# A change to a kernel

A Trainium2 kernel in raw Bass. Each change is traced through the code before it is run; then its result is given, and at the end why.

## The inputs

From the reference program:

~~~python
D_MODEL = 1024
BATCH = 1
SEQ = 512
DEPTH = 2
DEC_BATCH = 8
DEC_SEQ = 4
PAST_LEN = 2048
PAGE_SIZE = 128
F32 = jnp.float32
BRANCH_WIDTH = D_MODEL // 2
N_BRANCH = 4
A_HEAD_DIM = 64
A_HEADS = BRANCH_WIDTH // A_HEAD_DIM
A_KV_HEADS = A_HEADS // 2
IDX_HEADS = 8
IDX_DIM = 64
TOPK_MAX = 256
Q_BLOCK = 128
R_HEADS = 4
R_DK = BRANCH_WIDTH // R_HEADS
R_DV = BRANCH_WIDTH // R_HEADS
R_CHUNK = 128
ROPE_BASE = 10000.0
H_HEADS = 4
H_DK = 128
H_DV = BRANCH_WIDTH // H_HEADS
H_CHUNK = 64
MIN_FORGET = 1e-30
M_HEAD_DIM = 64
M_HEADS = BRANCH_WIDTH // M_HEAD_DIM
M_INNER = M_HEADS * M_HEAD_DIM
M_GROUPS = 2
M_STATE = 128
M_CONV = 4
M_CHUNK = 128
M_CONV_DIM = M_INNER + 2 * M_GROUPS * M_STATE
D_FF = -(-8 * D_MODEL // (3 * 256)) * 256
RMS_EPS = 1e-6
GN_EPS = 1e-6
MASK_VALUE = -1e30
SPLIT_POINTS = tuple(sum(SPLIT_SIZES[:i + 1]) for i in range(len(SPLIT_SIZES) - 1))
D_IN = sum(SPLIT_SIZES)
kernel_name = 'hybrid_dsa_retnet_hgrn2_mamba2_step'
~~~

The reference program's inputs, by name, type and shape:

~~~text
x_prompt: float32 [1, 512, 1024]
x_sample: float32 [8, 4, 1024]
cache_k: float32 [2, 160, 128, 4, 64]
cache_v: float32 [2, 160, 128, 4, 64]
cache_kidx: float32 [2, 160, 128, 64]
state_ret: float32 [2, 8, 4, 128, 128]
state_hgrn: float32 [2, 8, 4, 128, 128]
state_ssm: float32 [2, 8, 8, 64, 128]
state_conv: float32 [2, 8, 3, 1024]
page_table: int32 [8, 16]
norm1_g: float32 [2, 1024]
w_in: float32 [2, 1024, 11344]
q_norm_g: float32 [2, 64]
k_norm_g: float32 [2, 64]
lb_param: float32 [2, 512]
hgrn_norm_g: float32 [2, 128]
A_log: float32 [2, 8]
dt_bias: float32 [2, 8]
D_skip: float32 [2, 8]
conv_w: float32 [2, 4, 1024]
conv_b: float32 [2, 1024]
ssm_norm_g: float32 [2, 512]
w_branch: float32 [2, 4, 512, 1024]
w_out: float32 [2, 1024, 1024]
norm2_g: float32 [2, 1024]
w_gu: float32 [2, 1024, 5632]
w_down: float32 [2, 2816, 1024]
~~~

## The kernel

This version passes the check below. Parts that the changes do not touch are left out, as marked.

~~~python
from contextlib import ExitStack
import numpy as np
import concourse.bass as bass
from concourse import mybir
ALU = mybir.AluOpType
ACT = mybir.ActivationFunctionType
F32 = mybir.dt.float32
I32 = mybir.dt.int32
AX = mybir.AxisListType.X
P = 128
DM = 1024
SEQ = 512
# ... lines 13 to 17 left out
T = SEQ + NS
# ... lines 19 to 22 left out
KC = DM // P
DFF = 2816
FC = DFF // P
# ... lines 26 to 35 left out
for _n, _w in (("ident", 128), ("ones", 128), ("after", 128), ("tri", 128), ("lv_sum", 7 * 128), ("tri_s", 32), ("after_s", 32),
# ... lines 37 to 42 left out
AN = 17840
def constants():
# ... lines 45 to 52 left out
    put("ones", np.ones((P, P)))
# ... lines 54 to 109 left out
HALF = T // 2
LN_EXP = "natural_log_exp_and_others"
LAYER_SEMS = ("proj_ready", "taken_act", "taken_dve", "weights_in0", "weights_in1", "dve_step", "act_step",
              "merged", "spilled0", "spilled1", "spilled2", "spilled3", "h_ready", "next_tile_in", "ret_stored", "hgrn_stored", "ssm_stored", "x_saved", "x_back", "x_left_back", "q_in",
              "pe_left", "act_left", "dve_left", "pool_left", "sp_left")
ENGINES = ("pe", "act", "dve", "pool", "sp")
def trunk(nc, inp, out):
    es = ExitStack()
    with es:
        sems, stage_sems, stage_stack, group = {}, {}, [None], [None]
        group_sems = {}
        def S(name):
            if name in LAYER_SEMS:
                if name not in sems:
                    sems[name] = es.enter_context(nc.semaphore(name))
                return sems[name]
            if group[0] is not None:
                own, lent = group_sems[group[0]], group_sems.get({"d": "a", "f": "b"}.get(group[0]), {})
                if name not in own:
                    own[name] = list(lent.values())[len(own)] if len(own) < len(lent) else es.enter_context(nc.semaphore(name))
                return own[name]
            if name not in stage_sems:
                stage_sems[name] = stage_stack[0].enter_context(nc.semaphore(name))
            return stage_sems[name]
# ... lines 134 to 139 left out
                    def _(sp):
                        for sem in stage_sems.values():
                            sp.sem_clear(sem)
# ... lines 143 to 185 left out
        xT_ = sb("xT", KC * T)
        hT_ = sb("hT", KC * T)
        brT_ = sb("branchT", 16 * T)
        ring_ = sb("ring", 2 * KC * 512)
# ... lines 190 to 195 left out
        arena = sb("arena", AN)
# ... lines 197 to 200 left out
        ps = [es.enter_context(nc.psum_tensor(f"ps{i}", [P, 512], F32)) for i in range(8)]
        xT = xT_[:, :].rearrange("p (c t) -> p c t", c=KC)
        hT = hT_[:, :].rearrange("p (c t) -> p c t", c=KC)
        brT = brT_[:, :].rearrange("p (c t) -> p c t", c=16)
# ... lines 205 to 207 left out
        ident, ones, tri, after = K("ident"), K("ones"), K("tri"), K("after")
        eps = K("eps")
        sg = arena[:, AN - 4 * T:AN].rearrange("p (c t) -> p c t", c=4)
        gates = (sg, xT[:, 4:8, :])
        merge_tmp = arena[:, AN - 5 * T:AN - 4 * T].rearrange("p (i t) -> p i t", i=2)
        mg = arena[:, AN - 13 * T:AN - 5 * T].rearrange("p (c t) -> p c t", c=8)
        ANB = AN - 13 * T
        class Arena:
            def __init__(self, t, at=0, end=None):
                self.t, self.at, self.end = t, at, end
            def take(self, *dims):
                n = int(np.prod(dims))
                a = self.t[:, self.at:self.at + n]
                self.at += n
                assert self.end is None or self.at <= self.end, self.at
                if len(dims) == 1:
                    return a
                names = "abcd"[:len(dims)]
                return a.rearrange(f"p ({' '.join(names)}) -> p {' '.join(names)}",
                                   **{x: d for x, d in zip(names, dims)})
        pa = Arena(par, 0, 2112)
        g1, g2 = pa.take(KC), pa.take(KC)
# ... lines 230 to 255 left out
        jobs += [(f"gu{i}", i, 512) for i in range(11)]
        jobs += [(f"dn{m}", m, 256) for m in range(8)]
# ... lines 258 to 260 left out
        def slot3(j):
            return slot[j % 2].rearrange("p (c n) -> p c n", c=KC)
        def stream(sp, upto, l):
            for j in range(issued[0], min(upto, len(jobs))):
                name, at, w = jobs[j]
                if j >= 2:
                    before = jobs[j - 2][0]
                    if before[:2] in ("wo", "gu", "dn"):
                        m = int(before[2:])
                        pair = {"wo": 2 * m + 1, "gu": 4 + 2 * m + 1, "dn": 26 + m}[before[:2]]
                        sp.wait_ge(S("product_done"), ff_order[0][pair, 4])
# ... lines 272 to 278 left out
                elif name[:2] == "wo":
                    src = inp["w_out"][lay].rearrange("o (c p) n -> p (o c) n", p=P)[:, :, at * 512:at * 512 + 512]
                    sp.dma_start(dst, src).then_inc(S(f"weights_in{j % 2}"), 16)
                elif name[:2] == "gu":
# ... lines 283 to 286 left out
                elif name[:2] == "dn":
# ... lines 288 to 291 left out
                elif name == "ikiw":
# ... lines 293 to 299 left out
        def arrived(pe, j):
            n = sum(32 if jobs[i][0] == "ikiw" or jobs[i][0][:2] == "gu" else 16 for i in range(j % 2, j + 1, 2))
# ... lines 302 to 306 left out
        for name, _, _ in jobs:
            if name[:2] in ("wo", "gu", "dn"):
                continue
            if name[:2] in ("ga", "wb", "iq", "xb", "c0"):
                by = "dve" if name[:2] == "wb" else "act"
                table += [(name, False, dc * P, half, 4 if name[:2] == "wb" else KC, by) for dc in range(4) for half in range(2)]
            else:
                table += [(name, True, tt, 0, KC, "act") for tt in range(5)]
# ... lines 315 to 321 left out
        for k, row in enumerate(table):
            b = min(spare.get(row[0], (6, 7)), key=lambda i: last_use[i])
# ... lines 324 to 337 left out
        def product(pe, k, c):
# ... lines 339 to 346 left out
            if k == 0:
                pe.wait_ge(S("h_ready"), c + 1)
            bank = ps[bank_of[k]]
            if natural:
                t0, m = tiles[at]
                w = jobs[j][2]
                if in_strips(k):
                    for x in range(4):
                        mm = pe.matmul(bank[x * NS:x * NS + NS, 0:P], hT[:, c, t0:t0 + m], slot3(j)[:, c, x * P:x * P + P],
                                       start=(c == 0), stop=(c == kn - 1))
                else:
                    mm = pe.matmul(bank[0:m, 0:w], hT[:, c, t0:t0 + m], slot3(j)[:, c, 0:w], start=(c == 0), stop=(c == kn - 1))
            else:
                if name[:2] == "wb":
                    src = brT[:, 4 * jobs[j][1][0] + c, half * HALF:half * HALF + HALF]
                else:
                    src = hT[:, c, half * HALF:half * HALF + HALF]
                mm = pe.matmul(bank[:, 0:HALF], slot3(j)[:, c, at:at + P], src, start=(c == 0), stop=(c == kn - 1))
# ... lines 365 to 367 left out
        def take_act(act, k):
# ... lines 369 to 373 left out
            t = slice(half * HALF, half * HALF + HALF)
# ... lines 375 to 379 left out
            elif name == "akv" and in_strips(k):
# ... lines 381 to 383 left out
            elif name == "aq":
                ins = act.activation(keep_at["qn"][0:m, at, :], bank[0:m, :], ACT.Copy)
            elif name == "akv":
                act.activation(keep_at["kn"][0:m, at, :], bank[0:m, 0:256], ACT.Copy)
                ins = act.activation(keep_at["vn"][0:m, at, :], bank[0:m, 256:512], ACT.Copy)
            elif name == "iq":
                ins = act.activation(keep_at["iqT"][:, at // P, t], bank[:, 0:HALF], ACT.Copy)
            elif name == "ikiw":
# ... lines 392 to 395 left out
            elif name[:4] == "gate":
# ... lines 397 to 399 left out
                ins = act.activation(dst[:, at // P, t], bank[:, 0:HALF], ACT.Copy)
# ... lines 401 to 406 left out
            else:
# ... lines 408 to 411 left out
                if name[:3] == "xbc":
                    c = 4 * int(name[3]) + at // P
                    ins = act.activation(st[:, 0:HALF], bank[:, 0:HALF], ACT.Copy)
                    dst, src = (spill_x[c * P:c * P + P, t], st[:, 0:HALF])
                elif name == "c0":
                    ins = act.activation(st[:, 0:HALF], bank[:, 0:HALF], ACT.Silu)
                    dst, src = (spill_q[at:at + P, t], st[:, 0:HALF])
# ... lines 419 to 448 left out
        def take_dve(dve, k):
# ... lines 450 to 454 left out
            t = slice(half * HALF, half * HALF + HALF)
            if name[:2] == "wb":
# ... lines 457 to 460 left out
                if n == 0:
                    dve.tensor_tensor(dst, bank[:, 0:HALF], gate, ALU.mult).then_inc(S("taken_dve"), 1)
                else:
                    tm = merge_tmp[:, k % 2, :]
                    dve.tensor_tensor(tm, bank[:, 0:HALF], gate, ALU.mult).then_inc(S("taken_dve"), 1)
# ... lines 466 to 509 left out
        def prologue():
            ar = Arena(arena, 0, AN)
            xnat = ar.take(5, DM)
            with nc.Block() as block:
                @block.sync
                def _(sp):
                    sp.dma_start(cst[:, :], inp["consts"]).then_inc(S("consts_in"), 16)
                    sp.dma_start(xnat[:, 0:4, :], inp["x_prompt"].rearrange("o (t p) d -> p (o t) d", p=P)).then_inc(S("x_in"), 16)
                    sp.dma_start(xnat[0:NS, 4, :], inp["x_sample"].rearrange("b t d -> (b t) d")).then_inc(S("x_in"), 16)
                    with nc.allow_non_contiguous_dma(reason="page numbers, four pages to a chunk"):
                        for pg in range(4):
                            src = inp["page_table"].rearrange("(o b) (c g) -> g o (b c)", o=1, g=4)[pg]
                            sp.dma_start(rows_at[pg * 32:pg * 32 + 32, :], src.broadcast_to([32, NB * 4])).then_inc(S("pages_in"), 16)
                    sp.dma_start(lbt[:, :], inp["lb_param"].rearrange("(o l) n -> o (l n)", o=1).broadcast_to([P, 2 * 512])).then_inc(S("lb_in"), 16)
                    sp.wait_ge(S("x_in"), 32)
                @block.tensor
                def _(pe):
                    pe.wait_ge(S("consts_in"), 16)
                    pe.wait_ge(S("x_in"), 32)
                    for c in range(KC):
                        if c >= 2:
                            pe.wait_ge(S("x_taken"), c - 1)
                        for tt, (t0, m) in enumerate(tiles):
                            dst = ps[c % 2][:, t0:t0 + m] if m == P else ps[2 + c % 2][:, 0:m]
                            mm = pe.transpose(dst, xnat[0:m, tt, c * P:c * P + P], ident[0:m, 0:m])
                        mm.then_inc(S("x_turned"), 1)
                @block.scalar
                def _(act):
                    for c in range(KC):
                        act.wait_ge(S("x_turned"), c + 1)
                        act.activation(xT[:, c, 0:SEQ], ps[c % 2][:, :], ACT.Copy)
                        act.activation(xT[:, c, SEQ:T], ps[2 + c % 2][:, 0:NS], ACT.Copy).then_inc(S("x_taken"), 1)
                    act.wait_ge(S("lb_shifted"), 1)
                    act.activation(lbt[:, :], lbt[:, :], ACT.Exp).then_inc(S("lb_exp"), 1)
# ... lines 544 to 565 left out
            def _(sp):
                sp.sem_clear(S("dve_step"))
        vch.n = 0
        rstd = brT_[:, 0:T]
        def rms_dve(dve, gain, with_params, l):
            for c in range(KC):
                dve.tensor_tensor(hT[:, c, :], xT[:, c, :], xT[:, c, :], ALU.mult).then_inc(S("sq_ready1"), 1)
# ... lines 573 to 577 left out
            for c in range(KC):
                dve.scalar_tensor_tensor(hT[:, c, :], xT[:, c, :], gain[:, c:c + 1], rstd, ALU.mult, ALU.mult).then_inc(S("h_ready"), 1)
        def rms_pe(pe):
            for c in range(KC):
                pe.wait_ge(S("sq_ready1"), c + 1)
                for half in range(2):
                    mm = pe.matmul(ps[half][:, 0:HALF], ones, hT[:, c, half * HALF:half * HALF + HALF], start=(c == 0), stop=(c == KC - 1))
            mm.then_inc(S("sq_summed1"), 1)
        def rms_act(act, nth):
            act.preload_act_table_set("natural_log")
            act.wait_ge(S(f"sq_summed{nth}"), 1)
            act.activation(rstd[:, 0:HALF], ps[0][:, 0:HALF], ACT.Ln, bias=eps, scale=1.0 / DM)
            ach.link(act, act.activation(rstd[:, HALF:T], ps[1][:, 0:HALF], ACT.Ln, bias=eps, scale=1.0 / DM))
            act.activation(rstd, rstd, ACT.Exp, scale=-0.5).then_inc(S(f"rstd_ready{nth}"), 1)
        def load_params(sp, l):
# ... lines 593 to 598 left out
            with nc.allow_non_contiguous_dma(reason="small columns of parameters"):
                sp.dma_start(g1, col("norm1_g")).then_inc(S("params_in"), 16)
                sp.dma_start(g2, col("norm2_g")).then_inc(S("params_in"), 16)
# ... lines 602 to 607 left out
        def stage_a(l):
            lay = bass.ds(l, 1)
            ar = Arena(arena, 0, AN)
# ... lines 611 to 622 left out
            tmp = Arena(brT_, 4 * T, 16 * T).take(5, 512)
            kdup = ar.take(5, 4, 2, 64)
            ssq, ssk = ar.take(5 * 8), ar.take(5 * 4)
            with Part("a_norm", "a", 0) as a_norm:
                @a_norm.sync
                def _(sp):
                    stream(sp, 1, l)
                    load_params(sp, l)
                    sp.dma_start(saved_x, xT).then_inc(S("x_saved"), 16)
                    stream(sp, J["ikiw"] + 3, l)
                @a_norm.vector
                def _(dve):
                    rms_dve(dve, g1, True, l)
                @a_norm.gpsimd
                def _(pool):
                    for a in (qn, kn, vn, iwn):
                        ins = pool.memset(a[:, 4, :], 1.0)
                    pool.memset(ikd[:, 4, :, :], 1.0)
                    ins = pool.memset(dt[:, 4, :], 0.0)
                    ins.then_inc(S("a_padded"), 1)
                @a_norm.tensor
                def _(pe):
                    rms_pe(pe)
                    finish_to("pe", pe, "ikiw")
                @a_norm.scalar
                def _(act):
                    rms_act(act, 1)
                    act.wait_ge(S("a_padded"), 1)
                    keep_at.update(qn=qn, kn=kn, vn=vn, ikd=ikd, iwn=iwn, iqT=iqT)
                    finish_to("act", act, "ikiw")
# ... lines 653 to 655 left out
            with Part("a_turn", "a", 1) as a_turn:
                @a_turn.vector
                def _(dve):
                    for a, nh, ss, g, sem in ((qn, 8, ssq, gq, "q"), (kn, 4, ssk, gk, "k")):
                        a2 = a.rearrange("p t (h d) -> p (t h) d", d=64)
                        t2 = tmp.rearrange("p t n -> p (t n)")[:, 0:5 * nh * 64].rearrange("p (g d) -> p g d", d=64)
                        vch.link(dve, dve.tensor_tensor(t2, a2, a2, ALU.mult))
                        dve.tensor_reduce(ss, t2, AX, ALU.add).then_inc(S("qk_sq"), 1)
                        dve.wait_ge(S("qk_rstd"), 1 if sem == "q" else 2)
                        vch.link(dve, dve.tensor_tensor(a2, a2, bc(ss, 2, 64), ALU.mult))
                        dve.tensor_tensor(a2, a2, bc(g, 1, 5 * nh), ALU.mult).then_inc(S(sem + "_normed"), 1)
                    dve.wait_ge(S("k_normed"), 1)
                    for u in range(2):
                        ins = dve.tensor_copy(kdup[:, :, :, u, :], kn.rearrange("p t (h d) -> p t h d", d=64))
                        ins.then_inc(S("k_doubled"), 1)
# ... lines 671 to 689 left out
                def _(pe):
# ... lines 691 to 694 left out
                    for g in range(10):
# ... lines 696 to 705 left out
                        for i, (t0, m) in enumerate(tiles):
                            if g < 4:
                                src = qn[0:m, i, g * P:g * P + P]
                            elif g < 8:
# ... lines 710 to 718 left out
                def _(sp):
                    def rows(name):
                        return out[name][lay].rearrange("o b (t p) h d -> p (o b t) (h d)", p=P)
                    sp.wait_ge(S("k_normed"), 1)
                    sp.dma_start(rows("k_prompt"), kn[:, 0:4, :]).then_inc(S("a_stored"), 16)
                    sp.dma_start(rows("v_prompt"), vn[:, 0:4, :]).then_inc(S("a_stored"), 16)
                    sp.dma_start(out["kidx_prompt"][lay].rearrange("o b (t p) d -> p (o b t) d", p=P), ikd[:, 0:4, 0, :]).then_inc(S("a_stored"), 16)
                    sp.dma_start(out["k_sample"][lay].rearrange("o b t h d -> (o b t) (h d)"), kn[0:NS, 4, :]).then_inc(S("a_stored"), 16)
                    sp.dma_start(out["v_sample"][lay].rearrange("o b t h d -> (o b t) (h d)"), vn[0:NS, 4, :]).then_inc(S("a_stored"), 16)
                    sp.dma_start(out["kidx_sample"][lay].rearrange("o b t d -> (o b t) d"), ikd[0:NS, 4, 0, :]).then_inc(S("a_stored"), 16)
                    sp.wait_ge(S("a_stored"), 96)
            ar = Arena(arena, keep + 4 * T, AN)
# ... lines 731 to 740 left out
            with Part("a_attend", "a", 2) as a_attend:
                @a_attend.sync
                def _(sp):
                    stream(sp, J["r3"] + 3, l)
                @a_attend.tensor
                def _(pe):
                    share.point("pe", pe)
                    a_attend.enter("pe", pe)
                    for i in range(NT):
                        L = (i + 1) * P
                        q0 = i * P
                        for hp in range(4):
                            if hp >= 2:
                                pe.wait_ge(S("idx_relu"), 8 * i + 2 * hp - 2)
                            elif i:
# ... lines 756 to 879 left out
        def stage_a_sample(l, idx_at, keep, vn, kTs, iwn, qT, ikT, iqT):
            ar = Arena(arena, keep, AN)
# ... lines 882 to 884 left out
            ba = Arena(brT_, 4 * T, 16 * T)
            qz = ba.take(2, 8, 8, 4)
            iqz = ba.take(2, 8, 8, 4)
            kx = Arena(arena, AN - 2048, AN).take(4, 2, 4, 64)
# ... lines 889 to 894 left out
            ba2 = Arena(brT_, 4 * T + 1040, 16 * T)
# ... lines 896 to 898 left out
            ia = Arena(arena, idx_at, keep)
            pages += [ia.take(4, 256) for _ in range(2)]
            ar = Arena(arena, keep2, AN)
# ... lines 902 to 914 left out
            with Part("a_sample", "a", 3, ("pe", "pool")) as a_sample:
                @a_sample.sync
                def _(sp):
                    stream(sp, J["xbc1"] + 3, l)
                @a_sample.gpsimd
                def _(pool):
# ... lines 921 to 938 left out
                    for q in range(1, 64):
                        if 6 <= q < 38:
                            pool.wait_ge(S("k_turned"), 2 * (q - 6) + 2)
                        elif q >= 38:
# ... lines 943 to 1126 left out
                def _(dve):
# ... lines 1128 to 1140 left out
                    for h in range(8):
                        r, j, g2 = (h % 2) * 64, h // 4, (h // 2) % 2
                        ins = dve.tensor_copy(qz[g2 * 64:g2 * 64 + 64, j, :, h, :], qT[r:r + 64, h // 2, SEQ:T].rearrange("p (b t) -> p b t", b=NB))
# ... lines 1144 to 1174 left out
                    for h in range(8):
                        r, j, g2 = (h % 2) * 64, h // 4, (h // 2) % 2
                        src = ps[0][g2 * 64:g2 * 64 + 64, :].rearrange("p (j b h t) -> p j b h t", j=2, b=NB, h=8)[:, j, :, h, :]
                        dve.tensor_copy(brT[r:r + 64, h // 2, SEQ:T].rearrange("p (b t) -> p b t", b=NB), src)
        GAMMA = [1.0 - 2.0 ** (-5 - h) for h in range(4)]
        def stage_retention(l):
            lay = bass.ds(l, 1)
            ar = Arena(arena, 0, ANB)
# ... lines 1183 to 1189 left out
            sc = Arena(brT_, 8 * T, 16 * T)
# ... lines 1191 to 1194 left out
            qm = brT_[:, 8 * T + 2048:8 * T + 3072].rearrange("p (b n) -> p b n", b=NB)
# ... lines 1196 to 1199 left out
            with Part("retention", "b", 4) as retention:
# ... lines 1201 to 1292 left out
                def _(dve):
# ... lines 1294 to 1315 left out
                    for i, (t0, m) in enumerate(tiles):
# ... lines 1317 to 1346 left out
                        o, y, w, mean, sq = rows(ps[3]), rows(t2), rows(t1), sm[:, 0, 0:nh], sm[:, 1, 0:nh]
# ... lines 1348 to 1353 left out
                        dve.tensor_reduce(sq, w, AX, ALU.add).then_inc(S("b_sq"), 1)
                        share.point("dve", dve)
                        dve.wait_ge(S("b_rstd"), i + 1)
                        L(dve, dve.tensor_tensor(y, y, bc(sq, 2, P), ALU.mult))
# ... lines 1358 to 1372 left out
                def _(sp):
# ... lines 1374 to 1393 left out
                    sp.dma_start(xT[:, 0:4, :], spill_q.rearrange("(c p) t -> p c t", p=P)).then_inc(S("q_in"), 16)
# ... lines 1395 to 1399 left out
        def stage_hgrn(l):
            lay = bass.ds(l, 1)
            ar = Arena(arena, 0, ANB)
# ... lines 1403 to 1412 left out
            st = Arena(stage, 0, 4 * 512)
# ... lines 1414 to 1416 left out
            E = (Arena(brT_, 0, 4 * T).take(2, 8, P), Arena(brT_, 12 * T, 16 * T).take(2, 8, P))
            qT = xT[:, 0:4, :]
            s_in = inputs[:, 1]
            k_ht, g_ht, v_ht = (s_in[:, 0, n * P:n * P + P] for n in range(3))
            Es = Arena(brT_, 0, 4 * T).take(416)
            Ez = Es[:, 0:384].rearrange("p (h s t) -> p h s t", h=4, s=3)
            dec = Es[:, 384:416].rearrange("p (h b) -> p b h", h=4)
            sa = Arena(brT_, 12 * T, 16 * T)
# ... lines 1425 to 1435 left out
            with Part("hgrn", "c", 5) as hgrn:
# ... lines 1437 to 1587 left out
                def _(act):
# ... lines 1589 to 1619 left out
                    for i in range(4):
# ... lines 1621 to 1645 left out
                        act.activation(y, ps[3][:, :], ACT.Square).then_inc(S("c_squared"), 1)
# ... lines 1647 to 1661 left out
                    ach.link(act, act.activation(ys, ps[3][:, 0:P], ACT.Square, accum_out=sm[:, 0, 0:1]))
# ... lines 1663 to 1831 left out
        def stage_ssm(l):
            lay = bass.ds(l, 1)
            ar = Arena(arena, 0, ANB)
# ... lines 1835 to 1837 left out
            raw = Arena(brT_, 0, 8 * T).take(8, SEQ + 3)
            ar = Arena(arena, 2 * 4 * 512 + NB * 4 * P + 4 * P, ANB)
            raws = ar.take(8, NB, 7)
            xs_in = ar.take(8, NS)
            cv = Arena(brT_, 12 * T, 16 * T)
# ... lines 1843 to 1849 left out
            with Part("conv", "d", 6) as conv:
                @conv.gpsimd
                def _(pool):
                    pool.memset(raw[:, :, 0:3], 0.0).then_inc(S("d_padded"), 1)
# ... lines 1854 to 1882 left out
                def _(act):
# ... lines 1884 to 1892 left out
                    act.activation(au, au, ACT.Ln, bias=ones[:, 0:1]).then_inc(S("dt_log"), 1)
# ... lines 1894 to 1907 left out
                def _(pe):
# ... lines 1909 to 1919 left out
                    for i in range(4):
                        for n, w in enumerate((tri, after, ones)):
# ... lines 1922 to 1932 left out
                def _(sp):
                    for w in range(4):
                        sp.wait_ge(S(f"spilled{w}"), spilled_by("xbc1", w))
                    sp.dma_start(xT[:, 0:4, :], saved_x[:, 0:4, :]).then_inc(S("x_left_back"), 16)
# ... lines 1937 to 1942 left out
                    S0 = arena[:, 2 * 4 * 512:2 * 4 * 512 + NB * 4 * P].rearrange("p (b h e) -> p (b h) e", b=NB, h=4)
# ... lines 1944 to 1948 left out
            ar = Arena(arena, keep, ANB)
            z = ar.take(2, 512)
            h0 = Arena(brT_, 0, 8 * T).take(NB, 4, P)
# ... lines 1952 to 1972 left out
            with Part("scan", "d", 7) as scan:
                @scan.gpsimd
                def _(pool):
                    pool.wait_ge(S("ssm_in"), 64)
                    pool.wait_ge(S("ssm_decays"), 1)
                    pool.wait_ge(S("hs_turned"), 8)
                    for half in range(2):
                        for q in range(4):
                            st = h0[:, half * 4:half * 4 + 4, q, :]
                            pool.tensor_tensor(st, st, bc(dec[:, q, half * 4:half * 4 + 4], 2, P), ALU.mult).then_inc(S("ssm_decayed"), 1)
                @scan.sync
                def _(sp):
# ... lines 1985 to 1999 left out
                    sp.dma_start(xT[:, 4:8, :], saved_x[:, 4:8, :]).then_inc(S("x_back"), 16)
# ... lines 2001 to 2192 left out
                        dve.wait_ge(S(f"z_in{i % 2}"), 16 * (i // 2 + 1))
                        L(dve, dve.tensor_tensor(v3(t, m, 8), v3(xn, m, 8), bc(dskip[0:m, :], 2, 64), ALU.mult))
                        L(dve, dve.tensor_tensor(t[0:m, :], t[0:m, :], ps[5][0:m, :], ALU.add))
                        if i > 0:
                            L(dve, dve.tensor_tensor(v3(y, m, 8), ps[3][0:m, :].rearrange("p (k d) -> p k d", k=8), bc(ec[0:m, 0, :], 2, 64), ALU.mult))
                            L(dve, dve.tensor_tensor(t[0:m, :], t[0:m, :], y[0:m, :], ALU.add))
                        L(dve, dve.tensor_tensor(y[0:m, :], t[0:m, :], z[0:m, i % 2, :], ALU.mult))
                        L(dve, dve.tensor_tensor(t[0:m, :], y[0:m, :], y[0:m, :], ALU.mult))
                        dve.tensor_reduce(ss[0:m, :], v3(t, m, 2), AX, ALU.add).then_inc(S("d_sq"), 1)
                        if not last:
                            segments(i + 1)
                        share.point("dve", dve)
                        share.point("dve", dve)
                        dve.wait_ge(S("d_rstd"), i + 1)
                        L(dve, dve.tensor_tensor(v3(y, m, 2), v3(y, m, 2), bc(ss[0:m, :], 2, 256), ALU.mult))
                        dve.tensor_tensor(y[0:m, :], y[0:m, :], gssm[0:m, :], ALU.mult).then_inc(S("d_y"), 1)
                        dve.wait_ge(S("d_y_turned"), i + 1)
                        if last:
                            for half in range(2):
                                for q in range(4):
                                    n = 4 * half + q
                                    dve.wait_ge(S("ssm_add"), n + 1)
                                    dve.wait_ge(S("ssm_decayed"), n + 1)
                                    st = h0[:, half * 4:half * 4 + 4, q, :]
                                    dve.tensor_tensor(st, st, ps[added[q]][:, :].rearrange("p (b s) -> p b s", b=4), ALU.add).then_inc(S("ssm_new"), 1)
                                if half == 0:
                                    share.point("dve", dve)
                        else:
                            share.point("dve", dve)
                    share.end("dve", dve)
                    finish_to("dve", dve, "wb31")
        def stage_ff(l):
            ff = Arena(arena, 0, AN - 4 * T).take(FC, T)
            ff_end = FC * T
            rest = Arena(arena, ff_end, AN - 4 * T)
            br = Arena(brT_, T, 16 * T)
            t_gu = br.take(3, 4, HALF)
            s_wo = Arena(brT_, T, 16 * T).take(2, 3, 4, P)
# ... lines 2231 to 2236 stand in the diff
            gu, dn, n_all = 4, 26, 34
# ... lines 2238 to 2252 stand in the diff
                    for p in seven:
                        place(n, p)
            ff_order[0] = order
            def bank(n, p):
                return ps[bank_of[n, p]][:, lo]
            def kn(n):
                return 4 if n < dn else 6 if n < dn + 4 else 5
            def job_of(n):
                return J[f"wo{n // 2}" if n < gu else f"gu{(n - gu) // 2}" if n < dn else f"dn{n - dn}"]
            def weights(n):
                k = kn(n)
                if n < dn:
                    w = slot3(job_of(n))
                    a, b = (n % 2 * 256, n % 2 * 256 + P) if n < gu else (n % 2 * P, 256 + n % 2 * P)
                else:
                    w = slot[job_of(n) % 2].rearrange("p (c n) -> p c n", n=256)
# ... lines 2269 to 2274 stand in the diff
            def right(n):
                k = kn(n)
                src, c, t = (mg, 0, t_wo) if n < gu else (hT, 0, t_gu) if n < dn else (ff, 0, t_dn[0]) if n < dn + 4 else (ff, 12, t_dn[1])
# ... lines 2278 to 2283 stand in the diff
                    stream(sp, len(jobs), l)
# ... lines 2285 to 2303 stand in the diff
                        r11, r12, r21, r22, t1, t2, t4 = right(n)
                        left, r = {1: (l11, r11), 2: (l12, r21), 3: (s[:, 2], r22), 4: (l22, t4), 5: (s[:, 0], t1),
                                   6: (s[:, 1], t2), 7: (l21, r12)}[p]
# ... lines 2307 to 2315 stand in the diff
                                pe.wait_ge(S("t_ready"), 1 + firsts.index(n))
                        taken, copied = freed_by[n, p]
                        if copied:
                            pe.wait_ge(S("p1_copied"), copied)
                        elif taken:
                            pe.wait_ge(S("product_taken"), taken)
                        for c in range(k):
                            mm = pe.matmul(bank(n, p), left[:, c, :], r[:, c, :], start=(c == 0), stop=(c == k - 1))
                        mm.then_inc(S("product_done"), 1)
                @ff_part.scalar
                def _(act):
                    def copy_p1(n):
                        if gu + 2 <= n < dn + 2:
                            act.wait_ge(S("pair_done"), n - 1 - gu)
                        elif n >= 2:
                            act.wait_ge(S("product_taken"), 6 * (n - 2) + 2)
                        act.wait_ge(S("product_done"), order[n, 1])
                        act.activation(part_of[n % 2][0], bank(n, 1), ACT.Copy).then_inc(S("p1_copied"), 1)
# ... lines 2334 to 2340 stand in the diff
                    copy_p1(2)
                    squares(1)
# ... lines 2343 to 2368 stand in the diff
                        l11, l12, l21, l22 = weights(n)
                        s = sums(n)
                        vch.link(dve, dve.tensor_tensor(s[:, 0], l21, l22, ALU.add))
                        vch.link(dve, dve.tensor_tensor(s[:, 1], s[:, 0], l11, ALU.subtract))
                        dve.tensor_tensor(s[:, 2], l12, s[:, 1], ALU.subtract)
                        dve.tensor_tensor(l21, l11, l21, ALU.subtract).then_inc(S("s_ready"), 1)
# ... lines 2375 to 2380 stand in the diff
                        elif step == 2:
                            dve.tensor_tensor(t4, r21, t2, ALU.subtract)
                        else:
                            dve.tensor_tensor(r12, r22, r12, ALU.subtract).then_inc(S("t_ready"), 1)
                    def outputs(n):
                        a, u2, u3, c22 = part_of[n % 2]
                        p2, p3, p4, p5, p6, p7 = (bank(n, p) for p in range(2, 8))
                        gated, f = gu <= n < dn, (n if n < gu else n - dn) % 4
                        x11, x12, x21, x22 = xT[:, 2 * f, lo], xT[:, 2 * f, hi], xT[:, 2 * f + 1, lo], xT[:, 2 * f + 1, hi]
                        dve.wait_ge(S("p1_copied"), n + 1)
                        dve.wait_ge(S("product_done"), order[n, 6])
                        dve.tensor_tensor(u2, a, p6, ALU.add).then_inc(S("product_taken"), 1)
# ... lines 2393 to 2398 stand in the diff
                        dve.wait_ge(S("product_done"), order[n, 7])
                        dve.wait_ge(S("product_taken"), 6 * n + 1)
                        dve.tensor_tensor(u3, u2, p7, ALU.add).then_inc(S("product_taken"), 1)
                        if not gated:
                            vch.link(dve, dve.tensor_tensor(x12, x12, u2, ALU.add))
                            dve.wait_ge(S("product_taken"), 6 * n + 3)
                            vch.link(dve, dve.tensor_tensor(x22, x22, u3, ALU.add))
                            vch.link(dve, dve.tensor_tensor(x21, x21, u3, ALU.add))
                        dve.wait_ge(S("product_done"), order[n, 5])
                        dve.wait_ge(S("product_taken"), 6 * n + 3)
                        if gated:
                            dve.tensor_tensor(c22, u3, p5, ALU.add)
                        else:
                            dve.tensor_tensor(x22, x22, p5, ALU.add)
                        c12 = u2 if gated else x12
                        c21 = u3 if gated else x21
                        dve.tensor_tensor(c12, c12, p5, ALU.add).then_inc(S("product_taken"), 1)
# ... lines 2416 to 2429 stand in the diff
                    left_sums(1)
                    for n in range(4):
# ... lines 2432 to 2445 stand in the diff
                        outputs(n)
                        if gu + 14 <= n < gu + 18:
                            right_sums(dn, n - gu - 14)
                        if dn <= n < dn + 4:
                            right_sums(dn + 4, n - dn)
                        if n + 2 < n_all:
                            left_sums(n + 2)
        with nc.Fori(0, DEPTH) as l:
            stage_a(l)
            stage_retention(l)
            stage_hgrn(l)
            stage_ssm(l)
            stage_ff(l)
            norm_, turn_, attend_, sample_, retention_, hgrn_, conv_, scan_, ff_ = parts
            with nc.Block() as block:
                @block.tensor
                def _(pe):
                    norm_.all_of("pe", pe)
                    turn_.all_of("pe", pe)
                    attend_.all_of("pe", pe)
                    sample_.all_of("pe", pe)
                    retention_.all_of("pe", pe)
                    hgrn_.all_of("pe", pe)
                    conv_.all_of("pe", pe)
                    scan_.all_of("pe", pe)
                    ff_.all_of("pe", pe)
                @block.scalar
                def _(act):
                    norm_.all_of("act", act)
                    turn_.all_of("act", act)
                    attend_.all_of("act", act)
                    sample_.all_of("act", act)
                    retention_.all_of("act", act)
                    hgrn_.all_of("act", act)
                    conv_.all_of("act", act)
                    scan_.all_of("act", act)
                    ff_.all_of("act", act)
                @block.vector
                def _(dve):
                    norm_.all_of("dve", dve)
                    turn_.all_of("dve", dve)
                    attend_.all_of("dve", dve)
                    sample_.all_of("dve", dve)
                    retention_.all_of("dve", dve)
                    hgrn_.all_of("dve", dve)
                    conv_.all_of("dve", dve)
                    scan_.all_of("dve", dve)
                    ff_.all_of("dve", dve)
                @block.gpsimd
                def _(pool):
                    norm_.all_of("pool", pool)
                    turn_.all_of("pool", pool)
                    attend_.all_of("pool", pool)
                    sample_.all_of("pool", pool)
                    retention_.all_of("pool", pool)
                    hgrn_.all_of("pool", pool)
                    conv_.all_of("pool", pool)
                    scan_.all_of("pool", pool)
                    ff_.all_of("pool", pool)
# ... lines 2505 to 2525 left out
                def _(sp):
                    for sem in group_sems["f"].values():
                        sp.sem_clear(sem)
                    for name in LAYER_SEMS:
                        sp.sem_clear(S(name))
        def epilogue():
            ar = Arena(arena, 0, AN)
            yn = ar.take(5, DM)
            with nc.Block() as block:
                @block.tensor
                def _(pe):
                    for u in range(10):
                        i, half = u // 2, u % 2
                        t0, m = tiles[i]
                        if u >= 2:
                            pe.wait_ge(S("end_taken"), u - 1)
                        for c in range(4):
                            mm = pe.transpose(ps[u % 2][0:m, c * P:c * P + P], xT[:, half * 4 + c, t0:t0 + m], ident)
                        mm.then_inc(S("end_turned"), 1)
                @block.scalar
                def _(act):
                    for u in range(10):
                        i, half = u // 2, u % 2
                        m = tiles[i][1]
                        act.wait_ge(S("end_turned"), u + 1)
                        act.activation(yn[0:m, i, half * 512:half * 512 + 512], ps[u % 2][0:m, :], ACT.Copy).then_inc(S("end_taken"), 1)
                @block.sync
                def _(sp):
                    sp.wait_ge(S("end_taken"), 10)
                    sp.dma_start(out["y_prompt"].rearrange("o (t p) d -> p (o t) d", p=P), yn[:, 0:4, :]).then_inc(S("end_stored"), 16)
                    sp.dma_start(out["y_sample"].rearrange("b t d -> (b t) d"), yn[0:NS, 4, :]).then_inc(S("end_stored"), 16)
                    sp.wait_ge(S("end_stored"), 32)
# ... lines 2558 to 2578 left out
~~~

## The check

Each version is built for the chip and then run in the instruction-level simulator with its race detector on. The run must end, and the outputs must be finite and agree with the reference within bounds. A version can fail by a data race, a semaphore race, a deadlock, NaN or inf, wrong values, a read of memory that it has not written, or a refusal by the build. The simulator fills memory that was never written with NaN and refuses most reads of bytes that still belong to an earlier tile.

## Change 1, to the kernel above

~~~diff
--- before.py
+++ after.py
@@ -2231,6 +2231,7 @@
             t_wo = Arena(brT_, 7 * T, 16 * T).take(3, 4, HALF)
             t_dn = [br.take(3, 6, HALF), Arena(hT_, 0, KC * T).take(3, 5, HALF)]
             s_gu = [Arena(arena, ff_end, AN - 4 * T).take(3, 4, P), Arena(stage, 0, 4 * 512).take(3, 4, P)]
+            s_first = Arena(brT_, 13 * T, 16 * T).take(3, 4, P)
             s_dn = [rest.take(3, 6, P), Arena(brT_, T, 16 * T).take(3, 6, P)]
             part_of = [[sg[:, u + 2 * b, h * HALF:h * HALF + HALF] for u in range(2) for h in range(2)] for b in range(2)]
             lo, hi = slice(0, HALF), slice(HALF, T)
@@ -2238,15 +2239,22 @@
             seven = (1, 6, 2, 7, 5, 3, 4)
             event = {1: 0, 6: 1, 2: 2, 7: 3, 5: 4, 3: 5, 4: 6}
             order, free, bank_of, freed_by = {}, [(0, 0)] * 8, {}, {}
+            behind_sums, sums_banks = {}, set()
             def place(n, p):
                 order[n, p] = len(order) + 1
-                b = min(range(2 if n < gu else 0, 8), key=lambda i: free[i])
+                early = n < gu or (n < gu + 2 and p < 3)
+                b = min(range(2 if early else 0, 8), key=lambda i: free[i])
                 bank_of[n, p], freed_by[n, p] = b, free[b]
+                behind_sums[n, p] = b < 2 and b not in sums_banks
+                if b < 2:
+                    sums_banks.add(b)
                 free[b] = (6 * n + event[p], n + 1 if p == 1 else 0)
             for first, count in ((0, 4), (gu, 22), (dn, 4), (dn + 4, 4)):
                 u = 0
+                if first == gu:
+                    free[0] = free[1] = (6 * gu - 1, 0)
                 if first <= dn:
-                    for n, p in [(0, 1), (0, 2), (1, 1), (1, 2)] + [(n, p) for n in range(2) for p in (6, 7, 5, 3, 4)]:
+                    for n, p in [(0, 1), (1, 1), (0, 2), (1, 2)] + [(n, p) for n in range(2) for p in (6, 7, 5, 3, 4)]:
                         place(first + n, p)
                     u = 2
                 for n in range(first + u, first + count):
@@ -2269,6 +2277,8 @@
                     a, b = 0, P
                 return w[:, 0:k, a:a + P], w[:, k:2 * k, a:a + P], w[:, 0:k, b:b + P], w[:, k:2 * k, b:b + P]
             def sums(n):
+                if n == gu:
+                    return s_first
                 if n < dn:
                     return s_wo[:, n % 2] if n < gu else s_gu[n % 2]
                 return s_dn[n % 2][:, :, 0:kn(n), :]
@@ -2278,6 +2288,7 @@
                 return (src[:, c:c + k, lo], src[:, c:c + k, hi], src[:, c + k:c + 2 * k, lo], src[:, c + k:c + 2 * k, hi],
                         t[:, 0], t[:, 1], t[:, 2])
             firsts = (0, gu, dn, dn + 4)
+            sq = arena[:, 0:KC * T].rearrange("p (c t) -> p c t", c=KC)
             with Part("ff", "f", 8) as ff_part:
                 @ff_part.sync
                 def _(sp):
@@ -2285,19 +2296,12 @@
                 @ff_part.tensor
                 def _(pe):
                     ff_part.enter("pe", pe)
-                    def square_sums(n):
-                        for c in (2 * n, 2 * n + 1):
-                            pe.wait_ge(S("sq_ready2"), c + 1)
+                    for n, p in order:
+                        if (n, p) == (gu, 6):
+                            pe.wait_ge(S("sq_added"), KC - 1)
                             for half in range(2):
-                                mm = pe.matmul(ps[half][:, 0:HALF], ones, hT[:, c, half * HALF:half * HALF + HALF], start=(c == 0), stop=(c == KC - 1))
-                        if n == 3:
+                                mm = pe.matmul(ps[half][:, 0:HALF], ones, sq[:, 0, half * HALF:half * HALF + HALF])
                             mm.then_inc(S("sq_summed2"), 1)
-                    for n, p in order:
-                        if p == 1 and n in (2, 3):
-                            square_sums(n - 2)
-                        if p == 1 and n == gu:
-                            square_sums(2)
-                            square_sums(3)
                         k = kn(n)
                         l11, l12, l21, l22 = weights(n)
                         s = sums(n)
@@ -2307,9 +2311,13 @@
                         if p == 1:
                             arrived(pe, job_of(n))
                             if n == gu:
-                                pe.wait_ge(S("h_ready"), 2 * KC)
+                                pe.wait_ge(S("h_ready"), KC + 4)
                             if n in (dn, dn + 4):
                                 pe.wait_ge(S("pair_done"), 12 if n == dn else 22)
+                        if (n, p) == (gu, 2):
+                            pe.wait_ge(S("h_ready"), 2 * KC)
+                        if behind_sums[n, p] and n >= gu:
+                            pe.wait_ge(S("rstd_ready2"), 1)
                         if p == 6:
                             pe.wait_ge(S("s_ready"), n + 1)
                             if n in firsts:
@@ -2334,7 +2342,7 @@
                     def squares(n):
                         act.wait_ge(S("product_taken"), 6 * n + 6)
                         for c in (2 * n, 2 * n + 1):
-                            act.activation(hT[:, c, :], xT[:, c, :], ACT.Square).then_inc(S("sq_ready2"), 1)
+                            act.activation(sq[:, c, :], xT[:, c, :], ACT.Square).then_inc(S("sq_ready2"), 1)
                     copy_p1(0)
                     copy_p1(1)
                     squares(0)
@@ -2343,26 +2351,47 @@
                     copy_p1(3)
                     squares(2)
                     squares(3)
+                    copy_p1(gu)
+                    copy_p1(gu + 1)
                     rms_act(act, 2)
                     for n in range(gu, n_all):
-                        if n in (gu, dn):
+                        if n == dn:
                             copy_p1(n)
                             copy_p1(n + 1)
-                        elif n not in (gu + 1, dn + 1):
+                        elif n not in (gu, gu + 1, dn + 1):
                             copy_p1(n)
                         if n < dn:
                             c11, c12, _, _ = part_of[n % 2]
-                            act.wait_ge(S("product_taken"), 6 * n + 2)
+                            act.wait_ge(S("scaled_lo"), n - gu + 1)
                             act.activation(c11, c11, ACT.Silu).then_inc(S("gate_lo"), 1)
-                            act.wait_ge(S("product_taken"), 6 * n + 5)
+                            act.wait_ge(S("scaled_hi"), n - gu + 1)
                             act.activation(c12, c12, ACT.Silu).then_inc(S("gate_hi"), 1)
+                @ff_part.gpsimd
+                def _(pool):
+                    for c in range(1, KC):
+                        pool.wait_ge(S("sq_ready2"), c + 1)
+                        if c > 1:
+                            pool.wait_ge(S("sq_added"), c - 1)
+                        pool.tensor_tensor(sq[:, 0, :], sq[:, 0, :], sq[:, c, :], ALU.add).then_inc(S("sq_added"), 1)
+                    pool.wait_ge(S("rstd_ready2"), 1)
+                    for n in range(gu, dn):
+                        c11, c12, c21, c22 = part_of[n % 2]
+                        pool.wait_ge(S("product_taken"), 6 * n + 6)
+                        pool.tensor_tensor(c21, c21, rstd[:, lo], ALU.mult).then_inc(S("up_scaled"), 1)
+                        pool.tensor_tensor(c22, c22, rstd[:, hi], ALU.mult).then_inc(S("up_scaled"), 1)
+                        pool.wait_ge(S("up_scaled"), 2 * (n - gu) + 1)
+                        pool.wait_ge(S("gate_lo"), n - gu + 1)
+                        pool.tensor_tensor(ff[:, n - gu, lo], c21, c11, ALU.mult)
+                        pool.wait_ge(S("up_scaled"), 2 * (n - gu) + 2)
+                        pool.wait_ge(S("gate_hi"), n - gu + 1)
+                        pool.tensor_tensor(ff[:, n - gu, hi], c22, c12, ALU.mult).then_inc(S("pair_done"), 1)
                 @ff_part.vector
                 def _(dve):
                     def left_sums(n):
                         arrived(dve, job_of(n))
                         if n >= 2:
                             dve.wait_ge(S("product_done"), order[n - 2, 3])
-                        if n == gu:
+                        if n == gu + 1:
                             dve.wait_ge(S("product_done"), order[gu - 1, 4])
                         if n == dn + 1:
                             dve.wait_ge(S("product_done"), order[dn - 1, 4])
@@ -2375,6 +2404,9 @@
                     def right_sums(n, step):
                         r11, r12, r21, r22, t1, t2, t4 = right(n)
                         if step == 0:
+                            if n == gu:
+                                dve.wait_ge(S("product_done"), order[gu - 1, 3])
+                                dve.wait_ge(S("h_ready"), KC + 6)
                             vch.link(dve, dve.tensor_tensor(t1, r12, r11, ALU.subtract))
                         elif step == 1:
                             vch.link(dve, dve.tensor_tensor(t2, r22, t1, ALU.subtract))
@@ -2393,6 +2425,10 @@
                         dve.wait_ge(S("product_done"), order[n, 2])
                         if gated:
                             dve.tensor_tensor(a, a, p2, ALU.add).then_inc(S("product_taken"), 1)
+                            if n == gu:
+                                dve.wait_ge(S("rstd_ready2"), 1)
+                            dve.wait_ge(S("product_taken"), 6 * n + 2)
+                            dve.tensor_tensor(a, a, rstd[:, lo], ALU.mult).then_inc(S("scaled_lo"), 1)
                         else:
                             vch.link(dve, dve.tensor_tensor(x11, x11, a, ALU.add))
                             dve.tensor_tensor(x11, x11, p2, ALU.add).then_inc(S("product_taken"), 1)
@@ -2416,14 +2452,13 @@
                         dve.wait_ge(S("product_done"), order[n, 3])
                         dve.wait_ge(S("product_taken"), 6 * n + 4)
                         dve.tensor_tensor(c12, c12, p3, ALU.add).then_inc(S("product_taken"), 1)
+                        if gated:
+                            dve.wait_ge(S("product_taken"), 6 * n + 5)
+                            dve.tensor_tensor(c12, c12, rstd[:, hi], ALU.mult).then_inc(S("scaled_hi"), 1)
+                        if n == gu - 1:
+                            right_sums(gu, 0)
                         dve.wait_ge(S("product_done"), order[n, 4])
                         dve.tensor_tensor(c21, c21, p4, ALU.add).then_inc(S("product_taken"), 1)
-                        if gated:
-                            dve.wait_ge(S("product_taken"), 6 * n + 6)
-                            dve.wait_ge(S("gate_lo"), n - gu + 1)
-                            dve.tensor_tensor(ff[:, n - gu, lo], c21, a, ALU.mult)
-                            dve.wait_ge(S("gate_hi"), n - gu + 1)
-                            dve.tensor_tensor(ff[:, n - gu, hi], c22, c12, ALU.mult).then_inc(S("pair_done"), 1)
                     left_sums(0)
                     for step in range(4):
                         right_sums(0, step)
@@ -2432,14 +2467,15 @@
                         if n in (0, 2):
                             dve.wait_ge(S("x_left_back" if n == 0 else "x_back"), 16)
                         outputs(n)
+                        dve.wait_ge(S("product_taken"), 6 * n + 6)
+                        for c in (2 * n, 2 * n + 1):
+                            dve.tensor_scalar(hT[:, c, :], xT[:, c, :], g2[:, c:c + 1], None, ALU.mult).then_inc(S("h_ready"), 1)
                         if n < 2:
                             left_sums(n + 2)
-                    left_sums(gu)
-                    dve.wait_ge(S("rstd_ready2"), 1)
-                    for c in range(KC):
-                        dve.scalar_tensor_tensor(hT[:, c, :], xT[:, c, :], g2[:, c:c + 1], rstd, ALU.mult, ALU.mult).then_inc(S("h_ready"), 1)
+                        if n == 2:
+                            left_sums(gu)
                     dve.wait_ge(S("h_ready"), 2 * KC)
-                    for step in range(4):
+                    for step in range(1, 4):
                         right_sums(gu, step)
                     left_sums(gu + 1)
                     for n in range(gu, n_all):
~~~

### Trace

1. Hunks in order.
- `s_first`: new view, brT_ 13T..16T.
- `place`: (gu,1), (gu+1,1), (gu,2), (gu+1,2) kept off banks 0 and 1; pair order becomes 1,1,2,2; `free[0]`, `free[1]` reset at gu; `behind_sums` added.
- `sums(gu)` returns `s_first`; new view `sq` = arena 0..KC*T.
- PE: `square_sums` removed; one ones-matmul per half from `sq[:, 0]` before (gu,6), into ps[0] and ps[1]; waits on `sq_added`, `h_ready`, `rstd_ready2`.
- ACT: squares go to `sq`; `copy_p1(gu)` and `copy_p1(gu+1)` precede `rms_act`; Silu waits on `scaled_lo` and `scaled_hi`.
- Pool: adds squares, scales the up half, writes `ff`, increments `pair_done`.
- DVE: scales the gate half by rstd, loses the `ff` products, writes hT = xT*g2 after each of four outputs, runs `right_sums(gu, 0)` inside outputs(3) and `left_sums(gu)` after outputs(2).

2. Space. P is 128 and T = 544 (AN - 13T = 10768 is ANB). `s_first` needs 3*4*128 = 1536 columns; 3T = 1632, so it fits. `t_wo` is 7T + 6T = 7T..13T, so they only touch. `t_dn[0]` (7T..16T) overlaps `s_first`, but its first write follows outputs(gu+14), which has waited for products far after n = 4. `sq` is 0..4352; `mg` starts at 10768 and `s_gu[0]` at 11968. No live overlap within this part.

3. Is arena 0..4352 free of the scan's data when ACT writes `sq`? `squares(0)` waits `product_taken` 6, which follows product_done, which follows `ff_part.enter("pe", pe)`. What `enter` waits for, and where `ssm_stored` is met, is left out. The earlier `ff` write needed an ordering too, but came later, so that alone does not settle it. This stays an unseen risk.

4. Does hT hold the right values? outputs(n), n<4, finishes xT chunks 2n and 2n+1; DVE waits `product_taken` 6n+6 and writes hT there, so `h_ready` goes KC+2, KC+4, KC+6, 2KC. PE (gu,1) reads r11 = chunks 0..3 lo and waits KC+4. (gu,2) reads r21 = chunks 4..7 and waits 2KC; later products follow in PE order. `right_sums(gu,0)` reads chunks 0..3 and waits KC+6. Step 3 rewrites r12 only, which on PE only product 7 of each pair reads, (gu,7) first, behind `t_ready` 2. Closed.

5. Does t1 overwrite `s_wo` too early? t1 is T..3T, over `s_wo[:,0]` (544..2080). The wait `order[gu-1, 3]` puts all of n = 2 and n = 3's products 6, 5 and 3 behind it. t2 (1632..2720) and t4 (2720..3808) fall over `s_wo[:,1]`, whose last reader is that same product 3. Closed.

6. `s_ready` must rise in n order. Left sums run 0, 1, 2 after outputs(0), 3 after outputs(1), 4 after outputs(2), 5 before the gu loop, then n+2. Counts match `n + 1`. `s_gu[0]` is first written for n = 6, after outputs(4); n = 5 uses stage and waits `order[gu-1, 4]`. The gu0 weights wait for (1,4), so `left_sums(gu)` can get them. Closed.

7. Banks. First trip: (0,1)=2, (1,1)=3, (0,2)=4, (1,2)=5, (0,6)=6, (0,7)=7, then (0,5) takes 2 after `p1_copied` 1, (0,3) takes 6 after taken 1, (0,4) takes 4 after taken 2. (1,6) takes 7 at taken 3, (1,7) 2 at 4, (1,5) 6 at 5, (1,3) 4 at 6, (1,4) 3 after copied 2. Each needs only earlier outputs.
Taking the remaining n<4 in `seven` order, the gu start is: (4,1) bank 2 at taken 19, (5,1) bank 6 at 20, (4,2) bank 4 at 21, (5,2) bank 3 at 22. (4,6) takes bank 0 and (4,7) bank 1, both with `behind_sums`, so both wait `rstd_ready2`. ACT's reads of ps[0] and ps[1] are therefore over before a product overwrites them. Closed.

8. Is there a cycle around rstd? PE sums wait `sq_added` 7; pool adds c = 1..7, each behind `sq_ready2` c+1; ACT's `squares(3)` waits taken 24, the end of outputs(3). ACT then does copies 4 and 5 (taken 14 and 20, products (4,1) and (5,1), both before the sums in PE order), then `rms_act`. DVE's first rstd wait is in outputs(gu), after `order[gu, 6]`. No edge returns. The two matmuls omit `start` and `stop`; plain matmul calls are allowed that form, and each is a whole group in its own bank. Pool reads SBUF only, so the PSUM ban in the Trainium skill's GPSIMD page is respected.

9. Gate arithmetic. u2 = a + p6 is taken before `a` is scaled, so u2 and u3 remain unscaled. taken runs 6n+1 u2, +2 a, +3 u3, +4 c12+p5, +5 c12+p3, +6 c21. The lo scaling waits 6n+2, the hi scaling 6n+5, pool 6n+6. Column scaling commutes with the sums, so Silu(rstd*g)*(rstd*u) is the same value as before. c22 has no increment of its own, but precedes c21 on VectorE, whose queue the skill's PSUM page calls strict FIFO.

10. Pool's own reuse. That GPSIMD page warns that consecutive instructions are no barrier between cores. Each addend pass waits `sq_added` c-1; products wait `up_scaled` 2(n-gu)+1 and +2. All operands stay on the same partitions. `ff` chunk 0 overwrites `sq[:, 0]` only after `rstd_ready2`, which follows PE's read. Closed.

11. `ff` was written by DVE and DVE still reads it in `right_sums(dn, ...)` with no new wait. Is that a race? After outputs(18), DVE has `p1_copied` 19; ACT's copy_p1(18) waited `pair_done` 18-1-4 = 13, and chunks 0..11 need 12. At n = 26, step 0 of dn+4 reads chunks 12..16; copy_p1(26) waited 21. Step 1 reads chunks 17..21 after outputs(27); copy_p1(27) waited 22. Ordered at every trip. PE waits 12 and 22 itself.

12. part_of reuse: copy_p1(6) waits `pair_done` 1, so pool is done with n = 4's four parts; DVE's u2 for n = 6 follows `p1_copied` 7. Last: copy_p1(27) waits 22, which covers n = 25. In the dn pair, (27,1) now precedes (26,2); dn1 waits only for (25,4), so no stall.

13. New semaphores `sq_added`, `scaled_lo`, `scaled_hi` and `up_scaled` each have one incrementing engine and are cleared with group f. Whether Part accepts a gpsimd body for ff is not printed, but other parts use `@....gpsimd` and the final block already calls `ff_.all_of("pool", pool)`.

14. Weighing: every printed chain closes. The riskiest new access is DVE reading `ff` that pool writes, closed by `act.wait_ge(S("pair_done"), n - 1 - gu)`. The earlier use of arena 0..4352 rests on unseen entry code and is the chief remaining way to a data race. The forecast is a pass.

Verdict before the run: it passes the check (chance of passing: 80 in 100).

### Result

The version passed the check. It also gave the right result on a Trainium2 chip.

## Why change 1 passed

A near version failed with a data race:

~~~text
RaceCondition: Single-core race (core 0)
WRITE(arena) without proper synchronization with prior op READ(arena) which is PE instruction #3866, but this WRITE is only synchronized with PE instructions through #3863.
Prior Instruction I-4933 :  PE Matmult out=[dt.float32@ps5_set:[[512, 128], [1, 272]]] in=[dt.float32@arena_set+11856:[[17840, 128], [1, 272]], dt.float32@ring_set+1280:[[8192, 128], [1, 128]]] start_tensor_calc=False stop_tensor_calc=False tile_size=(128, 128) tile_position=(0, 0) 
[cut]
~~~

From that version to this one:

~~~diff
--- before.py
+++ after.py
@@ -2232,4 +2232,5 @@
             t_dn = [br.take(3, 6, HALF), Arena(hT_, 0, KC * T).take(3, 5, HALF)]
             s_gu = [Arena(arena, ff_end, AN - 4 * T).take(3, 4, P), Arena(stage, 0, 4 * 512).take(3, 4, P)]
+            s_first = Arena(brT_, 13 * T, 16 * T).take(3, 4, P)
             s_dn = [rest.take(3, 6, P), Arena(brT_, T, 16 * T).take(3, 6, P)]
             part_of = [[sg[:, u + 2 * b, h * HALF:h * HALF + HALF] for u in range(2) for h in range(2)] for b in range(2)]
@@ -2277,4 +2278,6 @@
                 return w[:, 0:k, a:a + P], w[:, k:2 * k, a:a + P], w[:, 0:k, b:b + P], w[:, k:2 * k, b:b + P]
             def sums(n):
+                if n == gu:
+                    return s_first
                 if n < dn:
                     return s_wo[:, n % 2] if n < gu else s_gu[n % 2]
~~~

The easiest place to break is the early `left_sums(gu)`, now issued after `outputs(2)`, while the n = 3 products still read `mg`. `mg` is arena 10768..15120, and `s_gu[0]` starts at `ff_end` = 22*544 = 11968 and ends at 13504, so it lies inside `mg`. The old kernel wrote it only after `dve.wait_ge(S("product_done"), order[gu - 1, 4])`, behind the last `mg` product. The change moves that wait to `n == gu + 1`.

The near version lacked `s_first`, so `sums(gu)` returned `s_gu[0]`. Its message fits (3,1). Arena 11856 is 10768 + 2*544, chunk 2 of r11, which runs to 12128 and overlaps 11968. Ring offset 1280 is 2*512 + 256, the l11 column of an odd n. Hand placement puts (3,1) in bank 5, matching ps5. `outputs(2)` had waited only for `order[n, 4]`; #3866 is the third PE instruction after #3863, likely c = 2 of (3,1).

`return s_first` moves the write to brT 13T..16T, which `t_wo` (7T..13T) only touches. `s_gu[0]` is then first written for n = 6, after `order[4, 3]`. The rule, an overlapping write must be ordered behind the read, comes from message and code.

The trace in hindsight. The forecast was right. Step 6 decided it: "`s_gu[0]` is first written for n = 6, after outputs(4)", with step 2's layout of `s_first`. The banks of step 7 recount, and continuing them gives (3,1) bank 5. The final step names the `ff` reads as riskiest; the near version shows the tighter place was the sums buffer inside `mg`, which the trace closed without saying why `s_first` was needed. Steps 3 and 13 rested on left-out lines: the entry ordering for arena 0..4352, and Part's acceptance of a gpsimd body. The pass shows no fault from either in the runs made.

To carry over. When a scratch write is moved earlier and its old wait goes to another iteration, compare the buffer's full range, not only its start, with every operand still being read, and find which wait now covers the last reader.
